# A change to a kernel

A Trainium2 kernel in raw Bass. Each change is traced through the code before it is run; then its result is given, and at the end why.

## The inputs

From the reference program:

~~~python
D_MODEL = 1024
BATCH = 1
SEQ = 512
DEPTH = 1
GRID_W = 64
CTX_LEN = 256
MIX_WIDTH = D_MODEL
POOL_WIDTH = MIX_WIDTH // 2
N_POOL_GROUPS = 4
POOL_GROUP_DIM = POOL_WIDTH // N_POOL_GROUPS
POOL_WINDOWS = (2, 4, 8, 16)
ATTN_WIDTH = MIX_WIDTH - POOL_WIDTH
N_HEADS = 8
HEAD_DIM = ATTN_WIDTH // N_HEADS
NA_KH = 8
NA_KW = 16
NA_QB = 16
NA_KB = 32
NA_NCB = GRID_W // NA_QB
D_FF = 4 * D_MODEL
N_MOD = 6
EPS = 1e-6
N_MEM = 256
MLA_HEADS = 4
QK_NOPE = 128
QK_ROPE = 64
QK_HEAD = QK_NOPE + QK_ROPE
V_HEAD = 128
Q_LORA = 384
KV_LORA = 256
ROPE_THETA = 10000.0
Q_BLOCK = 128
HG_HEADS = 4
HG_DK = 128
HG_DV = 128
HG_CHUNK = 64
MEM_HEADS = 4
MEM_HEAD_DIM = 128
MLA_WIDTH = MLA_HEADS * V_HEAD
HG_KWIDTH = HG_HEADS * HG_DK
HG_WIDTH = HG_HEADS * HG_DV
MEM_WIDTH = MEM_HEADS * MEM_HEAD_DIM
MIX_WIDTH_2 = MLA_WIDTH + HG_WIDTH + MEM_WIDTH
D_FF_2 = -(-8 * D_MODEL // (3 * 256)) * 256
IN_WIDTH = Q_LORA + KV_LORA + QK_ROPE + 2 * HG_KWIDTH + 2 * HG_WIDTH + MEM_WIDTH
def setup_inputs(seed=0):
    out = dict(first_inputs(seed))
    for name, value in second_inputs(seed + 1).items():
        if name != "x":
            out[name + "_2"] = value
    return out
def setup_inputs(seed=0):
    import zlib
    import numpy as np
    out = dict(_drawn_inputs(seed))
    spreads = {}
    factors = {'rpb': 8.0,
     'q_a_norm_2': 3.98,
     'mla_q_norm_2': 4.108,
     'mla_k_norm_2': 4.073,
     'hg_lb_logits_2': 8.0,
     'hg_out_norm_2': 4.307,
     'mem_q_norm_2': 3.57,
     'mla_out_norm_2': 3.622,
     'mem_out_norm_2': 3.83,
     'norm_ffn_2': 2.766}
    for name, (base, spread) in spreads.items():
        noise = np.random.default_rng([zlib.crc32(name.encode()), seed]).standard_normal(out[name].shape)
        drawn = base * np.exp(spread * noise) if base else spread * noise
        out[name] = __import__('jax').numpy.asarray(drawn.astype(out[name].dtype))
    for name, factor in factors.items():
        out[name] = (out[name] * factor).astype(out[name].dtype)
    return out
~~~

## The kernel

This version passes the check below. Parts that the changes do not touch are left out, as marked.

~~~python
import itertools
from collections import namedtuple
import numpy as np
import concourse.bass as bass
from concourse import mybir
F32 = mybir.dt.float32
F32R = mybir.dt.float32r
U8 = mybir.dt.uint8
I32 = mybir.dt.int32
ALU = mybir.AluOpType
ACT = mybir.ActivationFunctionType
AX = mybir.AxisListType.X
EPS = 1e-6
# ... lines 14 to 20 stand in the diff
def _vec_layout():
    at = 0
    for name, n in (("b_mod", 48), ("g_pre_mix", 8), ("g_post_mix", 8), ("g_pre_mlp", 8), ("g_post_mlp", 8),
                    ("pool_scale", 4), ("norm_mix_2", 8), ("norm_mem_2", 8), ("q_a_norm_2", 3),
# ... lines 25 to 32 left out
WIDE = {"w_in": (12, 16), "w_mem_kv_2": (4, 8), "w_in_2": (14, 18), "w_ukv_2": (4, 8)}
HALF = {"w_mlp_out": 16, "w_down_2": 11, "w_out_2": 4}
def plan_weights():
    plan = []
    def tile(name, m, ks, raw=False):
# ... lines 38 to 40 left out
    def group(tiles, ks):
        plan.extend((name, k, m, False) for k in ks for name, m in tiles)
# ... lines 43 to 45 left out
    for sec in range(2, 6):
# ... lines 47 to 54 left out
        tile("w_out", m, range(8))
# ... lines 56 to 61 left out
            tile("w_mlp_in", 16 * half + m, range(8))
# ... lines 63 to 94 left out
def _wide(name, m):
    lo, hi = WIDE.get(name, (0, 0))
    return lo <= m < hi
def _tables():
    place, split, count, final = {}, {}, [], {}
    for at, b in enumerate(PLAN):
# ... lines 101 to 106 left out
    for at, b in enumerate(PLAN):
        here = False
        if b and not b[3] and not (_wide(b[0], b[2]) and (b[2] - WIDE[b[0]][0]) % 4 != 3):
            here = final[b[0], b[2], b[1] // HALF.get(b[0], 32)] == at or (at + 1) % CB == 0 or at + 1 == len(PLAN) or PLAN[at + 1] is None
        n += here
        raised.append(here)
        count.append(n)
    return place, split, count, raised
# ... lines 115 to 123 stand in the diff
    return COUNT[PLACE[name, k, m]]
def chunk_done(i):
    return COUNT[SPLIT_AT[i] * CB + CB - 1]
def number(name, k, m):
    return SPLIT[PLACE[name, k, m] // CB]
# ... lines 129 to 133 left out
        self.engine, self.met = engine, {}
    def wait_ge(self, sem, value):
        if value > self.met.get(sem.name, 0):
            self.engine.wait_ge(sem, value)
            self.met[sem.name] = value
# ... lines 139 to 162 left out
ADD_V = before(x=4, c=7, m=7, h3=7)
ADD_G = before(y=7, f=7, lat=3, om=3, x2=10)
HI = before(first=16, mix=8, hm=8, h2=8, b=32, h3=8, lat=5, ml=4, h4=8, fb=22)
MULT = before(hc=8, h2=8)
FULL = before(first=16, hm=8, h2=8)
# ... lines 168 to 184 left out
NEAR, MEM0, LAT0, MEM1, LAT1 = 16, 32, 48, 16, 32
# ... lines 186 to 197 left out
KS = (0, 64, 192, 256)
def _banks():
    of, n = {}, 0
    def turn(*tiles):
        nonlocal n
        for t in tiles:
            of[t] = n % 7
            n += 1
# ... lines 206 to 214 stand in the diff
    turn(*(("w_in_2", m) for m in (10, 11, 12, 13, 6, 7, 8, 9)), *(("vt", i) for i in range(4)))
    n = 0
    beside = [("w_in_2", m) for m in BESIDE] + [("rope", 2)] + [("w_uq_2", m) for m in (4, 5, 0, 1)]
    beside += [("rope", 0), ("w_uq_2", 2), ("rope", 1), ("w_uq_2", 3)]
    beside += [("w_ukv_2", m) for m in range(4)] + [("vl", 0), ("vl", 1), ("part", 0), ("part", 1), ("vl", 2), ("vl", 3)]
# ... lines 220 to 223 left out
    for half in range(2):
        for m in range(11):
            turn(("w_gate_2", 11 * half + m), ("w_up_2", 11 * half + m))
        turn(*(("w_down_2", 8 * half + m) for m in range(8)))
    return of
BANK = _banks()
def build(nc, xt, xn, ctxt, memt, pos, wall, vec, cst, invc, hmask, rpbw, poolw, out):
# ... lines 231 to 237 stand in the diff
        return nc.alloc_sbuf_tensor_at(name, shape, dt, offset=base + offset)
    xT = at("xT", 0, [128, 8, 512])
    hH = at("hH", 16 * K, [128, 8, 512], F32R)
    hL = at("hL", 32 * K, [128, 8, 512], F32R)
    raw = [at("raw", (48 + 4 * i) * K, [128, CB * 128]) for i in range(NRAW)]
    wH = [at("wH", (64 + 4 * i) * K, [128, CB * 128], F32R) for i in range(NHL)]
    wL = [at("wL", (76 + 4 * i) * K, [128, CB * 128], F32R) for i in range(NHL)]
    tm = [at("tmp", (88 + 2 * i) * K, [128, 512]) for i in range(4)]
    rs = [at("rs", (96 + 2 * i) * K, [128, 512]) for i in range(2)]
    acc = [at("acc", (100 + 2 * i) * K, [128, 512]) for i in range(2)]
# ... lines 248 to 250 left out
    ones = at("ones", t0 + 5312, [128, 128])
    mod = at("mod", t0 + 5824, [128, 48, 2])
    coef = at("coef", t0 + 6208, [128, 5, 8])
# ... lines 254 to 256 left out
    R = t0 + 6656
    macc = [at("macc", R + (88 + 4 * i) * K, [128, 1024]) for i in range(2)]
# ... lines 259 to 263 left out
    vE = at("vE", R + 16 * K, [128, 4, 512])
    xc = vE[:, :, :].rearrange("p a (b t) -> p (a b) t", t=256)
    qT = at("qT", R + 24 * K, [128, 4, 512])
    kT = at("kT", R + 32 * K, [128, 4, 512])
    kcT = at("kcT", R + 40 * K, [128, 4, 256])
    vO = at("vO", R + 44 * K, [128, 3, 512])
    vC = at("vC", R + 50 * K, [128, 2, 512])
# ... lines 271 to 277 stand in the diff
    xsq = at("xsq", R, [128, 8, 512])
    pa = [at("pa", Q + 2112 * i, [128, 528]) for i in range(2)]
    icn = at("icn", Q + 4224, [128, 4, 512])
    pw = at("pw", Q + 4224 + 8 * K, [128, 4, 128])
    bra = [at("bra", Q + 2880 * i, [128, 720]) for i in range(2)]
# ... lines 283 to 289 left out
    xm = at("xm", R + 24 * K, [128, 8, 256])
    hmH = at("hmH", R + 32 * K, [128, 8, 256], F32R)
    hmL = at("hmL", R + 40 * K, [128, 8, 256], F32R)
# ... lines 293 to 296 left out
    Z = R + 30 * K
# ... lines 298 to 300 left out
    hm = at("hm", Z + 32 * K, [128, 8, 128], U8)
# ... lines 302 to 329 left out
    banks = nc.alloc_psum_tensor("bank", [128, 8, 512], F32)
    bank = [banks[:, i, :] for i in range(8)]
    STAT = bank[7]
# ... lines 333 to 335 left out
    def vcs(name):
        p, n = VEC[name]
        return vecs[:, p:p + n]
# ... lines 339 to 361 left out
    def tensor_program():
        pe = Queue(nc.tensor)
        matmul, transpose = nc.tensor.matmul, nc.tensor.transpose
        freed = [None] * 8
        def claim(b):
            if freed[b]:
                pe.wait_ge(*freed[b])
            return bank[b]
        def weights(name, k, m, width=1):
# ... lines 371 to 373 left out
            lo, hi = p % CB * 128, (p % CB + width) * 128
# ... lines 375 to 379 left out
        def tile(name, m, ks, outs, part=None):
            for n, k in enumerate(ks):
                if part is not None and n not in part:
                    continue
                w_h, w_l, raise_ = weights(name, k, m)
                for o, x in outs:
                    x_h, x_l, sem, value = x(k)
                    pe.wait_ge(sem, value)
# ... lines 388 to 398 stand in the diff
                        mm.then_inc(s.product, 1)
                    if beside is not None:
                        beside(k, m)
        def rows(name, m0, ks, tokens, outs, beside=None):
            for n, k in enumerate(ks):
                w_h, w_l, raise_ = weights(name, k, m0, 4)
                for x, o in zip(tokens, outs):
# ... lines 406 to 409 left out
                    mm = matmul(o, x_l, w_h, start=False, stop=n == len(ks) - 1)
                if raise_:
                    mm.then_inc(s.product, 1)
                if beside is not None:
                    beside(k)
        def statistic(name, parts, n=512):
            o = claim(7)
            for i, (sq, lo, hi) in enumerate(parts):
                mm = matmul(o[:, 0:n], ones[lo:hi, :], sq, start=i == 0, stop=i == len(parts) - 1)
            mm.then_inc(s.summed, 1)
            freed[7] = s.root, logged(name)
        def scores(a, i, parts):
            o = claim(a.sc(i))
            for lhsT, rhs, c0, c1, first, last in parts:
                mm = matmul(o[:, c0:c1], lhsT, rhs, start=first, stop=last)
            mm.then_inc(s.scores, 1)
            freed[a.sc(i)] = s.expd, a.base + i + 1
        def turn(a, i):
            o = claim(a.pt(i))
            pe.wait_ge(s.scaled, a.base + i + 1)
            for c in range(0, a.w(i), 128):
                mm = transpose(o[:, c:c + 128], a.P[i % 3][:, c:c + 128], ident)
            mm.then_inc(s.turned, 1)
            freed[a.pt(i)] = s.turned_sb, a.base + i + 1
        def weigh(a, i, o, values):
            pe.wait_ge(s.turned_sb, a.base + i + 1)
            for n, v in enumerate(values):
                mm = matmul(o, v, a.PT[i % 2][:, 128 * n:128 * n + 128], start=n == 0, stop=n == len(values) - 1)
            mm.then_inc(s.weighed, 1)
        def first_rows(p):
            quarter, half = divmod(p, 2)
            place = ROW_PLACE[p]
            pe.wait_ge(row_in[place], 16 * row_turn(p))
            pe.wait_ge(s.silu_c, 1)
            pe.wait_ge(s.mod_row, quarter)
            for i in range(4):
                mm = matmul(bank[6][32 * i:32 * i + 32, :], cond[:, 4 * half + i, :],
                            rows_[place][:, i // 2, 512 * (i % 2):512 * (i % 2) + 512], start=half == 0, stop=half == 1)
            mm.then_inc(s.mod_mm, 1)
        def first_columns(quarter):
            o = claim(7)
            pe.wait_ge(s.sel, 3)
            pe.wait_ge(s.mod_row, quarter + 1)
            for j in range(4):
                mm = matmul(o[:, 2 * j:2 * j + 2], mrow[quarter % 2][:, 128 * j:128 * j + 128], sel[:, 2, :], start=True,
# ... lines 455 to 467 stand in the diff
            pe.wait_ge(s.add_v, ADD_V.x + j // 2 + 1)
            mm = matmul(o, ones[:, :], xsq[:, j, :], start=j == 0, stop=j == 6)
        mm.then_inc(s.summed, 1)
        freed[7] = s.root, logged("x")
# ... lines 472 to 477 left out
        freed[6] = s.mod_row, 4
        def X1(k):
# ... lines 480 to 482 left out
        def other_quarters(k, m):
# ... lines 484 to 487 left out
            if (k, m) in ((0, 5), (2, 5), (3, 5)):
                first_columns(1 + (0, 2, 3).index(k))
            if (k, m) == (3, 0):
# ... lines 491 to 497 stand in the diff
            if m >= 6:
                tile("w_in", m, range(8), [(claim(BANK["w_in", m]), X1)])
            freed[BANK["w_in", m]] = s.q, m - 3
# ... lines 501 to 515 left out
        def first_scores(k):
            if k == 6:
                near_scores(0)
        def value_rows_of_first():
# ... lines 520 to 526 stand in the diff
            pe.wait_ge(s.q, p + 1)
            pe.wait_ge(s.k, 2 * p + 2)
            outs = [claim(b), claim(b + 1)]
            q_ = [qT[64 * e:64 * e + 64, p, 128 * nb:128 * nb + 128] for e in range(2)]
            for e in range(2):
                matmul(outs[e][:, 0:256], q_[e], kT[64 * e:64 * e + 64, p, ks:ks + 256], start=True, stop=True)
            for e in range(2):
                matmul(outs[e][:, 256:512], q_[e], kcT[64 * e:64 * e + 64, p, :], start=True, stop=True
                       ).then_inc(s.scores, 1)
                freed[b + e] = s.expd, 2 * i + e + 1
        def near_turn(i):
            for e in range(2):
                o = claim(2 + e)
                pe.wait_ge(s.scaled, 2 * i + e + 1)
                for c in range(0, 512, 128):
                    mm = transpose(o[:, c:c + 128], P1[i % 3][:, e, c:c + 128], ident)
                mm.then_inc(s.turned, 1)
                freed[2 + e] = s.turned_sb, 2 * i + e + 1
        def near_values(i):
            p, nb = divmod(i, 4)
            ks, b = KS[nb], near_sum(i)
            if nb == 0:
                claim(b)
            pe.wait_ge(s.v_a, 3)
            pe.wait_ge(s.v_v, 3)
            if ks % 128:
                pe.wait_ge(s.vo_in, 96)
            pe.wait_ge(s.turned_sb, 2 * i + 2)
            local = [(vE, ks // 128 + n) if ks % 128 == 0 else (vO, (ks - 64) // 128 + n) for n in range(2)]
            for n, (v, row) in enumerate(local + [(vC, 0), (vC, 1)]):
                for e in range(2):
                    h = 2 * p + e
                    mm = matmul(bank[b][64 * e:64 * e + 64, 128 * nb:128 * nb + 128], v[:, row, 64 * h:64 * h + 64],
                                PT1[i % 2][:, e, 128 * n:128 * n + 128], start=n == 0, stop=n == 3)
                    if n == 3:
                        mm.then_inc(s.weighed, 1)
# ... lines 563 to 592 stand in the diff
            if (k, m) == (1, 3):
# ... lines 594 to 600 stand in the diff
        sums = claim(7)
        def residual_sums(k):
            pe.wait_ge(s.sq, SQ.xt + k + 1)
            matmul(sums, ones[:, :], tm[2 + k % 2][:, :], start=k == 0, stop=k == 7).then_inc(s.xt_sum, 1)
        rows("w_mem_kv_2", 4, range(8), tokens(hmH, hmL, XM, 2), outs, residual_sums)
        freed[7] = s.root, logged("pre_mlp")
        for i in range(2):
            freed[BANK["mem_v", i]] = s.v_mem, i + 1
        def X2(k):
            return hH[:, k, :], hL[:, k, :], s.rest_g if k % 2 else s.rest_v, REST.h2 + k // 2 + 1
# ... lines 611 to 617 stand in the diff
            for m in ms:
                tile("w_mlp_in", m, range(8), [(claim(BANK["w_mlp_in", m]), X2)])
                freed[BANK["w_mlp_in", m]] = s.relu, m + 1
            def XB(k):
                return bH[:, k % 16, :], bL[:, k % 16, :], s.lo, LO.b + k + 1
            for m in range(8):
# ... lines 624 to 626 left out
                if half == 0 and m < 4:
                    pe.wait_ge(s.mk_sq, m + 1)
                    statistic(f"mk{m}", [(tm[3][:, 0:256], 0, 128)], 256)
        pe.wait_ge(s.add_g, ADD_G.f + 7)
        statistic("post_mlp", [(acc[0][:, :], 0, 128)])
# ... lines 632 to 638 stand in the diff
            b = BANK["w_in_2", 6 + h]
            tile("w_in_2", 6 + h, range(8), [(claim(b), X3)])
            freed[b] = s.q_raw, h + 1
            if h == 0:
                pe.wait_ge(s.add_v, ADD_V.h3 + 7)
# ... lines 644 to 650 left out
        def recurrence(which):
            ee, aa, px = EE[which], AA[which], PX[which]
            for n, h in enumerate((which, which + 2)):
                mm0, cp0, g0, v0, a0 = 11 * n, 8 * n, 10 * n, 5 * n, 3 * n
                def level(j, lhs, rhs):
                    b = next(ring)
                    o = claim(b)
                    for c in range(4):
                        d = slice(128 * c, 128 * c + 128)
                        mm = matmul(o[:, d], lhs[:, d], rhs[:, d], start=True, stop=True)
                    mm.then_inc(r_mm[which], 1)
# ... lines 662 to 678 left out
                for c in range(3):
                    mm = transpose(o[:, 128 * c:128 * c + 128], ek[:, 128 * c:128 * c + 128], ident)
                mm.then_inc(r_mm[which], 1)
# ... lines 682 to 688 left out
                for c in range(3):
                    d = slice(128 * c, 128 * c + 128)
                    mm = matmul(o[:, d], ek[:, d], vt[:, c, 128 * h:128 * h + 128], start=True, stop=True)
# ... lines 692 to 698 left out
                for c in range(4):
                    d = slice(128 * c, 128 * c + 128)
                    mm = matmul(o[:, d], vt[:, c, 128 * h:128 * h + 128], aa[:, d], start=True, stop=c == 0)
                    if c:
                        mm = matmul(o[:, d], px[:, 0, 128 * (c - 1):128 * c], eq[:, d], start=False, stop=True)
# ... lines 704 to 731 left out
        def value_rows(n):
            outs = [claim(BANK["vl", 2 * n + i]) for i in range(2)]
            for k in range(2):
# ... lines 735 to 737 left out
                for i, o in enumerate(outs):
                    t = slice(256 * n + 128 * i, 256 * n + 128 * i + 128)
                    mm = products(o, x_h[:, t], x_l[:, t], w_h, w_l, k == 0, k == 1)
# ... lines 741 to 751 left out
        def dense(d):
# ... lines 753 to 770 left out
            elif d < 30:
                j = d - 28
                if j == 0:
                    o = claim(7)
                    pe.wait_ge(s.root, rooted("lk"))
                    for i in range(4):
                        mm = matmul(o[:, i:i + 1], rs[0][0:1, 128 * i:128 * i + 128], ones[0:1, 0:1], start=True,
# ... lines 778 to 857 left out
        for m in range(8):
            tile("w_out_2", m, range(4), [(claim(BANK["w_out_2", m]), MM)])
            freed[BANK["w_out_2", m]] = s.x2_s, m + 1
            if m == 0:
                pe.wait_ge(s.add_g, ADD_G.x2 + 3)
                statistic("ol", [(acc[0][:, :], 0, 128)])
        def X4(k):
            return gH[:, k, :], gL[:, k, :], s.lo, LO.h4 + k + 1
        for half in range(2):
# ... lines 867 to 873 stand in the diff
                    freed[BANK[name, m]] = (s.ga if name == "w_gate_2" else s.gu), m + 1
                ms = ms[2:]
            for m in ms:
                tile("w_gate_2", m, range(8), [(claim(BANK["w_gate_2", m]), X4)])
# ... lines 878 to 886 left out
    def scalar_program():
# ... lines 888 to 891 left out
        def ahead(name, k, m, chunks=NHL):
            nonlocal split_n
            while split_n < reach(name, k, m, chunks):
                i = split_n
                c = SPLIT_AT[i]
                n = sum(b is not None for b in PLAN[c * CB:c * CB + CB]) * 128
                act.wait_ge(raw_in[i % NRAW], 16 * (i // NRAW + 1))
                if i >= NHL:
                    act.wait_ge(s.product, chunk_done(i - NHL))
                activation(wH[i % NHL][:, 0:n], raw[i % NRAW][:, 0:n], ACT.Copy).then_inc(s.w_hi, 1)
                split_n += 1
# ... lines 903 to 905 left out
        def copy(dst, src, sem, scale=None):
            if scale is None:
                activation(dst, src, ACT.Copy).then_inc(sem, 1)
            else:
                activation(dst, src, ACT.Copy, scale=scale).then_inc(sem, 1)
        def root(name, features, dst, n=512, from_=None):
            if from_ is None:
                act.wait_ge(s.summed, summed(name))
            else:
                act.wait_ge(*from_)
            activation(dst[:, 0:n], STAT[:, 0:n], ACT.Ln, bias=eps[:, 0:1], scale=1.0 / features).then_inc(s.root, 1)
            act.wait_ge(s.root, logged(name))
            activation(dst[:, 0:n], dst[:, 0:n], ACT.Exp, scale=-0.5).then_inc(s.root, 1)
# ... lines 919 to 1012 left out
        def near_turned(i):
            act.wait_ge(s.weighed, max(0, 2 * i - 2))
            for e in range(2):
                act.wait_ge(s.turned, 2 * i + e + 1)
                copy(PT1[i % 2][:, e, :], bank[2 + e], s.turned_sb)
        def near_out(i):
            p, nb = divmod(i, 4)
            if nb == 3:
                act.wait_ge(s.weighed, 2 * i + 2)
                activation(hH[:, 4 + p, :].rearrange("p (r c) -> p c r", c=64),
                           bank[near_sum(i)].rearrange("p (c r) -> p c r", r=8), ACT.Copy).then_inc(s.hi, 1)
        act.wait_ge(s.mod_acc, 24)
# ... lines 1025 to 1037 stand in the diff
                g = i // 2
                act.wait_ge(s.pool_y, g + 1)
                copy(hH[:, g, :], up[:, g, 0:512], s.hi)
# ... lines 1041 to 1047 stand in the diff
            if m == 0:
                act.wait_ge(s.summed, summed("x"))
                square(acc[0][:, :], b, s.y_sq)
            else:
                t = 2 + m % 2
# ... lines 1053 to 1060 stand in the diff
                act.wait_ge(s.summed, summed("ctx"))
                square(acc[1][:, 0:256], xm[:, 0, :], s.m_sq)
            else:
                t = 2 + j % 2
# ... lines 1065 to 1077 stand in the diff
            if k == 2:
                root("mix", 1024, rs[1])
        for k in range(8):
            ahead("w_mem_kv_2", k, 4)
# ... lines 1082 to 1084 left out
            act.wait_ge(s.add_v, ADD_V.m + 7)
            act.wait_ge(s.add_g, ADD_G.y + 7)
            square(tm[t][:, :], xT[:, k, :], s.sq)
            held[t] = s.xt_sum, k + 1
            if k % 2:
                m = k // 2
                act.wait_ge(s.product, done("w_mem_kv_2", 7, m))
                copy(kM[:, m, :], bank[BANK["w_mem_kv_2", m]][:, 0:256], s.k_mem)
        act.wait_ge(s.full, FULL.hm + 8)
        root("pre_mlp", 1024, rs[0], from_=(s.xt_sum, 8))
        act.wait_ge(s.product, done("w_out", 7, 7))
        for j in range(8):
            act.wait_ge(s.mult, MULT.h2 + j + 1)
            activation(hH[:, j, :], tm[j % 2][:, :], ACT.Identity, bias=mod[:, 24 + j, 0:1],
                       scale=coef[:, 3, j:j + 1]).then_inc(s.hi, 1)
        act.wait_ge(s.product, done("w_mem_kv_2", 7, 7))
        for i in range(2):
            copy(vM[:, i, :], bank[BANK["mem_v", i]], s.v_mem)
        def hidden(m):
            act.wait_ge(s.product, done("w_mlp_in", 7, m))
            act.wait_ge(s.lo, LO.b + max(0, m - 2))
            if m < 3:
                act.wait_ge(s.rest_g, REST.h2 + 4)
# ... lines 1108 to 1110 left out
            activation(t, bank[BANK["w_mlp_in", m]], ACT.Relu).then_inc(s.relu, 1)
# ... lines 1112 to 1431 left out
    def vector_program():
        dve = Queue(nc.vector)
        tt, ts, stt = nc.vector.tensor_tensor, nc.vector.tensor_scalar, nc.vector.scalar_tensor_tensor
        late_n = 0
        def rest(low, src, high, sem):
            tt(low, src, high.bitcast(F32), ALU.subtract).then_inc(sem, 1)
        def late_rows(n):
            nonlocal late_n
            for _ in range(n):
                (sec, k), pair = divmod(late_n, 8), FIRST + late_n // 2
                place = ROW_PLACE[pair]
                w, sums = rows_[place][:, late_n % 2, :], macc[sec % 2][:, :]
                dve.wait_ge(row_in[place], 16 * row_turn(pair))
                dve.wait_ge(s.silu_c, 2)
                ck = cc[:, 2 * k:2 * k + 1]
                if k == 0:
                    dve.wait_ge(s.mod_sum, max(0, sec - 1))
                    ts(sums, w, ck, None, ALU.mult).then_inc(s.mod_acc, 1)
                else:
# ... lines 1451 to 1459 stand in the diff
                s.biased, 1)
        def normalize(a, i):
            g, w, sm = a.base + i, a.w(i), small[i % 6]
# ... lines 1463 to 1466 left out
        nc.vector.memset(ones[:, :], 1.0).then_inc(s.ones, 1)
        nc.vector.memset(eps[:, :], EPS).then_inc(s.ones, 1)
        nc.vector.memset(cond[:, :, :], 0.0).then_inc(s.ones, 1)
        for j in range(0, 8, 2):
            dve.wait_ge(s.sq, SQ.x + j + 2)
            tt(xsq[:, j, :], xsq[:, j, :], xsq[:, j + 1, :], ALU.add).then_inc(s.add_v, 1)
        dve.wait_ge(s.ident_in, 16)
        for i in range(2):
            tt(sel[:, i, :], ident[:, 64 * i:64 * i + 2], ident[:, 64 * i + 32:64 * i + 34], ALU.add).then_inc(s.sel, 1)
        dve.wait_ge(s.sel, 2)
        tt(sel[:, 2, :], sel[:, 0, :], sel[:, 1, :], ALU.add).then_inc(s.sel, 1)
# ... lines 1478 to 1482 left out
        def first_coefficients(quarter):
            f0 = 2 * quarter
            dve.wait_ge(s.mod_col, quarter + 1)
            tt(view(mod[:, f0, :], 0, [[16, 2], [2, 2], [1, 2]]),
               STAT[:, 0:8].rearrange("p (s j c) -> p s j c", j=2, c=2),
               view(vcs("b_mod"), f0, [[8, 2], [1, 2], [0, 2]]), ALU.add).then_inc(s.mod_ab, 1)
            dve.wait_ge(s.mod_ab, quarter + 1)
            stt(out=view(coef[:, 0, f0:f0 + 2], 0, [[8, 2], [1, 2]]),
                in0=view(mod[:, 8 + f0, :], 0, [[1, 2], [2, 2]]), scalar=1.0,
                in1=view(vcs("g_pre_mix"), f0, [[0, 2], [1, 2]]), op0=ALU.add, op1=ALU.mult).then_inc(s.coef_a, 1)
        def scaled(j):
            tt(xq[:, j, :], xq[:, j, :], rs[0][:, :], ALU.mult).then_inc(s.x_scaled, 1)
        def first_norm(quarter):
# ... lines 1496 to 1498 left out
            for i in range(2):
                j = 2 * quarter + i
                dve.wait_ge(s.rest_g if i else s.rest_v, REST.first + n)
                ts(tm[i][:, :], xq[:, j, :], coef[:, 0, j:j + 1], mod[:, j, 0:1], ALU.mult, ALU.add).then_inc(s.full, 1)
# ... lines 1503 to 1550 left out
        def window(g):
# ... lines 1552 to 1556 left out
            while step < w:
                o = pa[i % 2][:, 0:length - step]
                dve.wait_ge(s.pooled, n)
                tt(o, src[:, 0:length - step], src[:, step:length], ALU.add).then_inc(s.pooled, 1)
# ... lines 1561 to 1576 left out
        def near_top(i):
            p, nb = divmod(i, 4)
            o = banks[:, near_bank(i):near_bank(i) + 2, :]
            dve.wait_ge(s.scores, 2 * i + 2)
            dve.wait_ge(s.bias, 6 * p + 6)
            tt(o[:, :, 0:256], o[:, :, 0:256], bms[p % 2][:, :, (0, 1, 1, 2)[nb], :], ALU.add).then_inc(s.biased, 1)
            dve.wait_ge(s.biased, i + 1)
            nc.vector.tensor_reduce(small[i % 6][:, 0:2], o, AX, ALU.max, negate=True).then_inc(s.top, 1)
        def near_normalize(i):
            sm = small[i % 6]
            dve.wait_ge(s.expd, 2 * i + 2)
            nc.vector.reciprocal(sm[:, 4:6], sm[:, 2:4]).then_inc(s.recip, 1)
            dve.wait_ge(s.recip, i + 1)
            for e in range(2):
                ts(P1[i % 3][:, e, :], P1[i % 3][:, e, :], sm[:, 4 + e:5 + e], None, ALU.mult).then_inc(s.scaled, 1)
        def near_low(p):
            dve.wait_ge(s.hi, HI.mix + MIXED[4 + p])
            rest(hL[:, 4 + p, :].rearrange("p (r c) -> p c r", c=64),
# ... lines 1595 to 1625 stand in the diff
                if j >= 2:
                    dve.wait_ge(s.rest_g if j % 2 else s.rest_v, REST.hm + j // 2)
                stt(out=tm[j % 2][:, 0:256], in0=xm[:, j, :], scalar=vc("norm_mem_2", j), in1=rs[0][:, 0:256],
                    op0=ALU.mult, op1=ALU.mult).then_inc(s.full, 1)
            if j and j % 2:
# ... lines 1631 to 1636 stand in the diff
        for j in range(8):
            dve.wait_ge(s.y, j + 1)
            stt(out=y[:, j, :], in0=y[:, j, :], scalar=coef[:, 2, j:j + 1], in1=rs[1][:, :], op0=ALU.mult,
                op1=ALU.mult).then_inc(s.post, 1)
            dve.wait_ge(s.post, 2 * j + 1)
            tt(xT[:, j, :], xT[:, j, :], y[:, j, :], ALU.add).then_inc(s.post, 1)
        dve.wait_ge(s.root, rooted("pre_mlp"))
        dve.wait_ge(s.rest_g, REST.hm + 4)
        for j in range(9):
            if j < 8:
                if j >= 2:
                    dve.wait_ge(s.rest_g if j % 2 else s.rest_v, REST.h2 + j // 2)
                tt(tm[j % 2][:, :], xT[:, j, :], rs[0][:, :], ALU.mult).then_inc(s.mult, 1)
            if j:
                i = j - 1
                t = tm[i % 2][:, :]
                dve.wait_ge(s.hi, HI.h2 + i + 1)
                dve.wait_ge(s.mult, MULT.h2 + i + 1)
                ts(t, t, coef[:, 3, i:i + 1], mod[:, 24 + i, 0:1], ALU.mult, ALU.add).then_inc(s.full, 1)
                if i % 2 == 0:
                    dve.wait_ge(s.full, FULL.h2 + i + 1)
                    rest(hL[:, i, :], t, hH[:, i, :], s.rest_v)
        def angles():
# ... lines 1660 to 1667 left out
            dve.wait_ge(s.mod_sum, 4)
# ... lines 1669 to 1671 left out
            ts(nn, ang, 1.0 / TWO_PI, MAGIC, ALU.mult, ALU.add).then_inc(s.angle, 1)
            dve.wait_ge(s.angle, 2)
            ts(nn, nn, MAGIC, None, ALU.subtract).then_inc(s.angle, 1)
            for n, c in enumerate((C1, C2, C3)):
                dve.wait_ge(s.angle, 3 + n)
                stt(out=ang, in0=nn, scalar=-c, in1=ang, op0=ALU.mult, op1=ALU.add).then_inc(s.angle, 1)
            dve.wait_ge(s.angle, 6)
            ts(nn, ang, TWO_PI / 4, None, ALU.add).then_inc(s.angle, 1)
# ... lines 1680 to 1993 left out
    def gpsimd_program():
        pool = Queue(nc.gpsimd)
        tt = nc.gpsimd.tensor_tensor
        split_n = 0
        def ahead(name, k, m, chunks=NHL):
            nonlocal split_n
            while split_n < reach(name, k, m, chunks):
                i = split_n
                c = SPLIT_AT[i]
                n = sum(b is not None for b in PLAN[c * CB:c * CB + CB]) * 128
                pool.wait_ge(s.w_hi, i + 1)
                tt(wL[i % NHL][:, 0:n], raw[i % NRAW][:, 0:n], wH[i % NHL][:, 0:n].bitcast(F32),
                   ALU.subtract).then_inc(s.w_lo, 1)
                split_n += 1
        def rest(low, src, high, sem):
            tt(low, src, high.bitcast(F32), ALU.subtract).then_inc(sem, 1)
        def add_squares(sums, j, there, first):
            pool.wait_ge(there, first + j + 1)
            tt(sums, sums, tm[2 + j % 2][:, :], ALU.add).then_inc(s.add_g, 1)
        def first_rest(which, j):
            low, high = (hL[:, j, :], hH[:, j, :]) if which == "x" else (hcL[:, j, :], hcH[:, j, :])
            n = normed(which, j)
            pool.wait_ge(s.full, FULL.first + 2 * n + 2)
            pool.wait_ge(s.hi, HI.first + 2 * n + 2)
# ... lines 2018 to 2031 left out
        pool.wait_ge(s.hi, HI.first + 2 * n + 2)
        pool.wait_ge(s.full, FULL.first + 2 * n + 2)
# ... lines 2034 to 2042 left out
        def bias(h):
            pool.wait_ge(bias_in[h % 2], 16 * (h // 2 + 1))
            pool.wait_ge(s.cst_in, 16)
            if h >= 4:
                pool.wait_ge(s.biased, 4 * (h // 2 - 1))
            for n, j0 in enumerate((16, 8, 0)):
                src = bra[h % 2][:, :].rearrange("p (j f) -> p j f", f=15)[:, 16 - j0:48 - j0, 0:8][:, ::-1, ::-1]
                tt(bms[h // 2 % 2][:, h % 2, n, :].rearrange("p (j f) -> p j f", f=8), src,
                   cs[:, O_NA + 256 * n:O_NA + 256 * n + 256].rearrange("p (j f) -> p j f", f=8),
                   ALU.add).then_inc(s.bias, 1)
        pool.wait_ge(s.pool_mm, 4)
        bias(0)
# ... lines 2055 to 2082 stand in the diff
            ahead("w_mem_kv_2", k, 4)
        for j in (1, 3, 5, 7):
            pool.wait_ge(s.full, FULL.h2 + j + 1)
            pool.wait_ge(s.hi, HI.h2 + j + 1)
            rest(hL[:, j, :], tm[1][:, :], hH[:, j, :], s.rest_g)
        for half in range(2):
# ... lines 2089 to 2092 left out
            for m in range(8):
                for k in range(16 * half, 16 * half + 16):
                    ahead("w_mlp_out", k, m)
                if half and m:
                    if m > 1:
                        pool.wait_ge(s.add_g, ADD_G.f + m - 1)
                    add_squares(acc[0][:, :], m, s.sq, SQ.f)
        for j in range(8):
            if j % 2:
                pool.wait_ge(s.post2, j + 1)
                tt(xT[:, j, :], xT[:, j, :], y[:, j, :], ALU.add).then_inc(s.add2_g, 1)
# ... lines 2104 to 2229 left out
    def sync_program():
        sp = Queue(nc.sync)
        def bias_load(h):
            if h >= 2:
                sp.wait_ge(s.bias, 3 * (h - 1))
            nc.sync.dma_start(bra[h % 2][:, :], rpbw[h]).then_inc(bias_in[h % 2], 16)
        def rows_load(*pairs):
            for p in pairs:
# ... lines 2238 to 2240 left out
                elif q is not None:
                    sp.wait_ge(s.mod_acc, 2 * (q - FIRST) + 2)
                nc.sync.dma_start(rows_[ROW_PLACE[p]][:, :, :], wall[2 * p:2 * p + 2].rearrange("c p n -> p c n")
                                  ).then_inc(row_in[ROW_PLACE[p]], 16)
# ... lines 2245 to 2260 left out
        first_v, first_out = number("w_in", 0, 12), number("w_out", 0, 0)
        first_f = number("w_in_2", 0, 10)
        for i in range(5, len(SPLIT)):
            if i == first_v + NRAW:
                sp.wait_ge(s.pool_mm, 4)
# ... lines 2266 to 2279 stand in the diff
                sp.wait_ge(s.mod_acc, 24)
                nc.sync.dma_start(xT[:, :, :], xn).then_inc(s.xn_in, 16)
            if i == first_out + NRAW + NHL:
                sp.wait_ge(s.weighed, 32)
                rows_load(20, 21, 22, 23)
            if i == first_f + NRAW:
                sp.wait_ge(s.lo, LO.b + 32)
                for n in range(2):
                    nc.sync.dma_start(tm[n][:, :], hmask[:, 4 * n:4 * n + 4, :].rearrange("p l t -> p (l t)")
                                      ).then_inc(row_in[n], 16)
# ... lines 2290 to 2350 left out
    mats.update(w_in_2=w2, w_uq_2=uq, w_ukv_2=ukv)
# ... lines 2352 to 2392 left out
~~~

## The check

Each version is built for the chip and then run in the instruction-level simulator with its race detector on. The run must end, and the outputs must be finite and agree with the reference within bounds. A version can fail by a data race, a semaphore race, a deadlock, NaN or inf, wrong values, a read of memory that it has not written, or a refusal by the build. The simulator fills memory that was never written with NaN and refuses most reads of bytes that still belong to an earlier tile. The race detector takes semaphore waits and drains, with what follows from them, as order. Queue order serves between TensorE's matmuls and transposes, except in the row-tile case below; on another engine it does not order a compute instruction's write after an earlier compute instruction's read, whatever the distance. It also counts as data races, when nothing orders them, two engines on one PSUM bank and 32-partition quadrant, reads included; two matmuls from different row tiles of one tiling mode into one bank and quadrant; and two Pool instructions in which different Q7 cores both read or both write the same 16 partitions, the cores being counted from each operand's start partition. A wait on an engine's compute instruction covers its earlier compute instructions. Most reads of SBUF or PSUM bytes last written under another tensor's name are refused, padding included.

## Change 1, to the kernel above

~~~diff
--- before.py
+++ after.py
@@ -14,7 +14,7 @@
 NEG = -1e30
 NRAW = 4
 NHL = 3
-NROW = 4
+NROW = 5
 CB = 8
 BESIDE = (22, 23, 24, 25, 0, 1, 2, 3, 4, 5, 18, 19, 20, 21)
 VEC = {}
@@ -115,9 +115,9 @@
 PLACE, SPLIT, COUNT, RAISED = _tables()
 SPLIT_AT = list(SPLIT)
 FIRST, PAIRS = 8, 24
-ROW_PLACE = [p % NROW if p < 20 else 2 + p % 2 for p in range(PAIRS)]
+ROW_PLACE = [p % 4 if p < 20 else (2, 4)[p % 2] for p in range(PAIRS)]
 def row_turn(p):
-    return ROW_PLACE[:p + 1].count(ROW_PLACE[p])
+    return sum(min(q, 3) == min(ROW_PLACE[p], 3) for q in ROW_PLACE[:p + 1])
 def row_ahead(p):
     return max((q for q in range(p) if ROW_PLACE[q] == ROW_PLACE[p]), default=None)
 def done(name, k, m):
@@ -206,9 +206,10 @@
     turn(*(("w_in", m) for m in range(8)))
     for m in range(8, 12):
         turn(("w_in", m), ("ctx", m), ("pool", m - 8))
-    n = 0
-    turn(*(("w_out", m) for m in range(8)))
-    turn(*(("w_mem_kv_2", m) for m in range(4)), ("mem_v", 0), ("mem_v", 1))
+    of.update((("w_out", m), b) for m, b in enumerate((6, 0, 4, 5, 1, 2, 3, 6)))
+    of.update((("w_mem_kv_2", m), b) for m, b in enumerate((0, 4, 5, 1)))
+    of.update((("mem_v", i), 2 + i) for i in range(2))
+    n = 4
     for half in range(2):
         turn(*(("w_mlp_in", 16 * half + m) for m in range(16)))
         turn(*(("w_mlp_out", 8 * half + m) for m in range(8)))
@@ -231,7 +232,7 @@
     s = Signals(*[nc.alloc_semaphore(f"s_{n}") for n in SIGNALS])
     raw_in = (s.raw0, s.raw1, s.raw2, s.raw3)
     bias_in = (s.bias0_in, s.bias1_in)
-    row_in = (s.rows0, s.rows1, s.rows2, s.rows3)
+    row_in = (s.rows0, s.rows1, s.rows2, s.rows3, s.rows3)
     K = 1024
     base = 16512
     def at(name, offset, shape, dt=F32):
@@ -271,7 +272,7 @@
     up = at("up", R + 54 * K, [128, 4, 528])
     Q = R + 54 * K + 8448
     xq = at("xq", Q, [128, 8, 512])
-    rows_ = [at("rows", at_, [128, 2, CB * 128]) for at_ in (0, 8 * K, Q + 18176, R + 46 * K)]
+    rows_ = [at("rows", at_, [128, 2, CB * 128]) for at_ in (0, 8 * K, Q + 18176, R + 46 * K, R)]
     mrow = [at("mrow", R + (24 + 2 * i) * K, [128, 512]) for i in range(2)]
     cond = at("cond", R + 28 * K, [128, 8, 32])
     sel = at("sel", R + 29 * K, [128, 3, 2])
@@ -388,11 +389,12 @@
                     mm = products(o, w_h, w_l, x_h, x_l, n == 0, n == len(ks) - 1)
                 if raise_:
                     mm.then_inc(s.product, 1)
-        def group(tiles, ks, x, outs, beside=None):
+        def group(tiles, ks, x, beside=None, width=512):
             for n, k in enumerate(ks):
                 x_h, x_l, sem, value = x(k)
                 pe.wait_ge(sem, value)
-                for (name, m), o in zip(tiles, outs):
+                for name, m in tiles:
+                    o = (bank[BANK[name, m]] if n else claim(BANK[name, m]))[:, 0:width]
                     w_h, w_l, raise_ = weights(name, k, m)
                     mm = products(o, w_h, w_l, x_h, x_l, n == 0, n == len(ks) - 1)
                     if raise_:
@@ -455,13 +457,15 @@
                             stop=True)
             mm.then_inc(s.mod_col, 1)
             freed[7] = s.mod_ab, quarter + 1
-        def late_columns(sec):
+        def late_columns(*secs):
             o = claim(7)
-            pe.wait_ge(s.mod_acc, 8 * (sec - 1))
-            for j in range(8):
-                mm = matmul(o[:, j:j + 1], macc[sec % 2][:, 128 * j:128 * j + 128], ones[:, 0:1], start=True, stop=True)
-            mm.then_inc(s.mod_sum, 1)
-            freed[7] = s.mod_late, sec - 1
+            for i, sec in enumerate(secs):
+                pe.wait_ge(s.mod_acc, 8 * (sec - 1))
+                for j in range(8):
+                    mm = matmul(o[:, 8 * i + j:8 * i + j + 1], macc[sec % 2][:, 128 * j:128 * j + 128], ones[:, 0:1],
+                                start=True, stop=True)
+                mm.then_inc(s.mod_sum, 1)
+            freed[7] = s.mod_late, secs[-1] - 1
         pe.wait_ge(s.ones, 3)
         o = claim(7)
         for j in range(0, 8, 2):
@@ -491,7 +495,7 @@
                 pe.wait_ge(s.add_v, ADD_V.c + 7)
                 statistic("ctx", [(acc[1][:, 0:256], 0, 128)], 256)
         first = [("w_in", m) for m in range(6)]
-        group(first, range(8), X1, [claim(BANK[t]) for t in first], other_quarters)
+        group(first, range(8), X1, other_quarters)
         for m in range(4):
             freed[BANK["w_in", m]] = s.u, m + 1
         for m in range(4, 8):
@@ -520,7 +524,7 @@
             outs = [claim(i) for i in range(6)]
             rows("w_in", 12, range(8), tokens(hH, hL, X1, 4) + tokens(hcH, hcL, XC, 2), outs, first_scores)
             for i in range(6):
-                freed[i] = (s.v_a if i % 2 else s.v_v), (2, 2, 3, 3, 1, 1)[i]
+                freed[i] = (s.v_a if i % 2 else s.v_v), (3, 3, 2, 2, 1, 1)[i]
         def near_scores(i):
             p, nb = divmod(i, 4)
             ks, b = KS[nb], near_bank(i)
@@ -563,30 +567,39 @@
             if nb == 3:
                 freed[b] = s.attended, p + 1
         value_rows_of_first()
-        for i in range(NEAR + 3):
-            if 0 < i < NEAR:
-                near_scores(i)
-            if 0 <= i - 2 < NEAR:
-                near_turn(i - 2)
-            if 0 <= i - 3 < NEAR:
+        near_scores(1)
+        near_turn(0)
+        near_scores(2)
+        near_values(0)
+        for i in range(3, NEAR):
+            near_scores(i)
+            near_turn(i - 2)
+            if i > 3:
                 near_values(i - 3)
         def MX(k):
             return hH[:, k, :], hL[:, k, :], *((s.mix, k + 1) if k < 4 else (s.attended, k - 3))
-        def late_sums(k, m):
-            if k < 2 and m == 3:
-                late_columns(3 + k)
-        group([("w_out", m) for m in range(4)], range(8), MX, [claim(BANK["w_out", m]) for m in range(4)],
-              late_sums)
+        def drain(k, m):
+            if (k, m) == (0, 1):
+                near_turn(NEAR - 2)
+                near_values(NEAR - 3)
+            if (k, m) == (0, 3):
+                near_turn(NEAR - 1)
+                near_values(NEAR - 2)
+            if (k, m) == (1, 3):
+                near_values(NEAR - 1)
+            if (k, m) == (2, 1):
+                late_columns(3, 4)
+            if (k, m) == (5, 3):
+                pe.wait_ge(s.add_v, ADD_V.m + 7)
+                statistic("mem", [(acc[1][:, 0:256], 0, 128)], 256)
+        group([("w_out", m) for m in range(4)], range(8), MX, drain)
         for m in range(4):
             freed[BANK["w_out", m]] = s.y_sq, m + 1
         for m in range(4, 8):
             tile("w_out", m, range(8), [(claim(BANK["w_out", m]), MX)])
             freed[BANK["w_out", m]] = s.y_sq, m + 1
-            if m == 4:
+            if m == 6:
                 late_columns(5)
-            if m == 5:
-                pe.wait_ge(s.add_v, ADD_V.m + 7)
-                statistic("mem", [(acc[1][:, 0:256], 0, 128)], 256)
         def XM(k):
             return hmH[:, k, :], hmL[:, k, :], s.rest_g if k % 2 else s.rest_v, REST.hm + k // 2 + 1
         def mixer_statistic(k, m):
@@ -594,7 +607,7 @@
                 pe.wait_ge(s.add_g, ADD_G.y + 7)
                 statistic("mix", [(acc[0][:, :], 0, 128)])
         kv = [("w_mem_kv_2", m) for m in range(4)]
-        group(kv, range(8), XM, [claim(BANK[t])[:, 0:256] for t in kv], mixer_statistic)
+        group(kv, range(8), XM, mixer_statistic, 256)
         for m in range(4):
             freed[BANK["w_mem_kv_2", m]] = s.k_mem, m + 1
         outs = [claim(BANK["mem_v", i]) for i in range(2)]
@@ -611,7 +624,7 @@
         for half in range(2):
             ms = [16 * half + m for m in range(16)]
             if half == 0:
-                group([("w_mlp_in", m) for m in ms[:4]], range(8), X2, [claim(BANK["w_mlp_in", m]) for m in ms[:4]])
+                group([("w_mlp_in", m) for m in ms[:4]], range(8), X2)
                 for m in ms[:4]:
                     freed[BANK["w_mlp_in", m]] = s.relu, m + 1
                 ms = ms[4:]
@@ -632,7 +645,7 @@
         def X3(k):
             return hH[:, k, :], hL[:, k, :], s.lo, LO.h3 + k + 1
         fs = [("w_in_2", m) for m in (10, 11, 12, 13)]
-        group(fs, range(8), X3, [claim(BANK[t]) for t in fs])
+        group(fs, range(8), X3)
         for h in range(4):
             freed[BANK[fs[h]]] = s.f_raw, h + 1
         for h in range(4):
@@ -867,7 +880,7 @@
             ms = [11 * half + m for m in range(11)]
             if half == 0:
                 tiles = [("w_gate_2", 0), ("w_up_2", 0), ("w_gate_2", 1), ("w_up_2", 1)]
-                group(tiles, range(8), X4, [claim(BANK[t]) for t in tiles])
+                group(tiles, range(8), X4)
                 pe.wait_ge(s.add_g, ADD_G.x2 + 10)
                 statistic("ffn", [(acc[1][:, :], 0, 128)])
                 for name, m in tiles:
@@ -1025,13 +1038,15 @@
         near_exponent(0)
         act.wait_ge(s.product, done("w_in", 7, 15))
         copy(vC[:, 1, :], bank[5], s.v_a)
+        copy(vE[:, 3, :], bank[3], s.v_a)
         copy(vE[:, 1, :], bank[1], s.v_a)
-        copy(vE[:, 3, :], bank[3], s.v_a)
         for i in range(NEAR + 3):
+            if i == 1:
+                near_turned(0)
+            if 0 < i - 2 < NEAR:
+                near_turned(i - 2)
             if 0 < i < NEAR:
                 near_exponent(i)
-            if 0 <= i - 2 < NEAR:
-                near_turned(i - 2)
             if 0 <= i - 3 < NEAR:
                 near_out(i - 3)
             if i % 2 == 1 and i < 8:
@@ -1041,7 +1056,6 @@
             if i in (5, 9, 13):
                 ahead("w_out", (i - 5) // 4, 0, 1)
         def mixer_tile(m):
-            ahead("w_out", 7, m)
             act.wait_ge(s.product, done("w_out", 7, m))
             b = bank[BANK["w_out", m]]
             copy(y[:, m, :], b, s.y)
@@ -1053,8 +1067,6 @@
                 room(t)
                 square(tm[t][:, :], b, s.y_sq)
                 held[t] = s.add_g, ADD_G.y + m
-        for m in range(4):
-            mixer_tile(m)
         act.wait_ge(s.mem_in, 16)
         for j in range(8):
             if j == 0:
@@ -1065,13 +1077,13 @@
                 room(t)
                 square(tm[t][:, 0:256], xm[:, j, :], s.m_sq)
                 held[t] = s.add_v, ADD_V.m + j
-        for m in range(4, 8):
+        ahead("w_out", 7, 0, 1)
+        root("mem", 1024, rs[0], 256)
+        for j in range(8):
+            act.wait_ge(s.full, FULL.hm + j + 1)
+            copy(hmH[:, j, :], tm[j % 2][:, 0:256], s.hi)
+        for m in range(8):
             ahead("w_out", 7, m)
-            if m == 5:
-                root("mem", 1024, rs[0], 256)
-                for j in range(8):
-                    act.wait_ge(s.full, FULL.hm + j + 1)
-                    copy(hmH[:, j, :], tm[j % 2][:, 0:256], s.hi)
             mixer_tile(m)
         for k in range(0, 8, 2):
             ahead("w_mem_kv_2", k, 0)
@@ -1451,9 +1463,9 @@
                     dve.wait_ge(s.mod_acc, late_n)
                     stt(out=sums, in0=w, scalar=ck, in1=sums, op0=ALU.mult, op1=ALU.add).then_inc(s.mod_acc, 1)
                 late_n += 1
-        def late_vector(sec):
+        def late_vector(sec, at_=0):
             dve.wait_ge(s.mod_sum, sec - 1)
-            tt(mod[:, 8 * sec:8 * sec + 8, 0], STAT[:, 0:8], vcs("b_mod")[:, 8 * sec:8 * sec + 8],
+            tt(mod[:, 8 * sec:8 * sec + 8, 0], STAT[:, at_:at_ + 8], vcs("b_mod")[:, 8 * sec:8 * sec + 8],
                ALU.add).then_inc(s.mod_late, 1)
         def top(a, i):
             nc.vector.tensor_reduce(small[i % 6][:, 0:1], bank[a.sc(i)][:, 0:a.w(i)], AX, ALU.max, negate=True).then_inc(
@@ -1595,31 +1607,26 @@
                  bank[near_sum(4 * p)].rearrange("p (c r) -> p c r", r=8),
                  hH[:, 4 + p, :].rearrange("p (r c) -> p c r", c=64), s.attended)
         near_top(0)
+        near_normalize(0)
         dve.wait_ge(s.product, done("w_in", 7, 15))
         dve.wait_ge(s.mod_acc, 24)
         nc.vector.tensor_copy(vC[:, 0, :], bank[4]).then_inc(s.v_v, 1)
+        nc.vector.tensor_copy(vE[:, 2, :], bank[2]).then_inc(s.v_v, 1)
         nc.vector.tensor_copy(vE[:, 0, :], bank[0]).then_inc(s.v_v, 1)
-        nc.vector.tensor_copy(vE[:, 2, :], bank[2]).then_inc(s.v_v, 1)
-        for i in range(NEAR + 3):
-            if 0 < i < NEAR:
+        for i in range(1, NEAR + 4):
+            if i < NEAR:
                 near_top(i)
-            if 0 <= i - 1 < NEAR:
+            if 0 < i - 1 < NEAR:
                 near_normalize(i - 1)
-            if i > 2 and i % 4 == 2:
+            if i % 4 == 3 and i > 3:
                 near_low(i // 4 - 1)
-        late_vector(3)
-        late_vector(4)
-        late_rows(8)
-        dve.wait_ge(s.mod_late, 3)
-        tt(coef[:, 2, :], mod[:, 16:24, 0], vcs("g_post_mix"), ALU.mult).then_inc(s.coef_b, 1)
-        stt(out=coef[:, 3, :], in0=mod[:, 32:40, 0], scalar=1.0, in1=vcs("g_pre_mlp"), op0=ALU.add,
-            op1=ALU.mult).then_inc(s.coef_b, 1)
         for j in range(1, 8):
             dve.wait_ge(s.m_sq, j + 1)
             if j > 1:
                 dve.wait_ge(s.add_v, ADD_V.m + j - 1)
             tt(acc[1][:, 0:256], acc[1][:, 0:256], tm[2 + j % 2][:, 0:256], ALU.add).then_inc(s.add_v, 1)
-        late_vector(5)
+        late_vector(3)
+        late_vector(4, 8)
         dve.wait_ge(s.root, rooted("mem"))
         for j in range(9):
             if j < 8:
@@ -1631,6 +1638,12 @@
                 dve.wait_ge(s.hi, HI.hm + j)
                 dve.wait_ge(s.full, FULL.hm + j)
                 rest(hmL[:, j - 1, :], tm[0][:, 0:256], hmH[:, j - 1, :], s.rest_v)
+        late_rows(8)
+        dve.wait_ge(s.mod_late, 3)
+        tt(coef[:, 2, :], mod[:, 16:24, 0], vcs("g_post_mix"), ALU.mult).then_inc(s.coef_b, 1)
+        stt(out=coef[:, 3, :], in0=mod[:, 32:40, 0], scalar=1.0, in1=vcs("g_pre_mlp"), op0=ALU.add,
+            op1=ALU.mult).then_inc(s.coef_b, 1)
+        late_vector(5)
         dve.wait_ge(s.root, rooted("mix"))
         dve.wait_ge(s.coef_b, 2)
         dve.wait_ge(s.xn_in, 16)
@@ -2055,28 +2068,31 @@
         bias(1)
         for k in range(8):
             ahead("w_in", k, 12)
+        bias(2)
+        bias(3)
         for i in range(NEAR + 3):
             if i % 2 == 1 and i < 8:
                 g = i // 2
                 pool.wait_ge(s.hi, HI.mix + MIXED[g])
                 rest(hL[:, g, :], up[:, g, 0:512], hH[:, g, :], s.mix)
-            if i % 4 == 1 and i < 12:
+            if i in (5, 9):
                 bias(i // 2 + 2)
                 bias(i // 2 + 3)
+            if i == NEAR:
+                pool.wait_ge(s.scores, 2 * NEAR)
+                nc.gpsimd.dma_start(xm[:, :, :], memt).then_inc(s.mem_in, 16)
             if i in (5, 9, 13):
                 ahead("w_out", (i - 5) // 4, 0, 1)
-        pool.wait_ge(s.weighed, 32)
-        nc.gpsimd.dma_start(xm[:, :, :], memt).then_inc(s.mem_in, 16)
-        ahead("w_out", 7, 3)
-        for m in range(1, 8):
+        ahead("w_out", 7, 0, 1)
+        for j in (1, 3, 5, 7):
+            pool.wait_ge(s.hi, HI.hm + j + 1)
+            rest(hmL[:, j, :], tm[1][:, 0:256], hmH[:, j, :], s.rest_g)
+        for m in range(8):
             ahead("w_out", 7, m)
-            if m == 5:
-                for j in (1, 3, 5, 7):
-                    pool.wait_ge(s.hi, HI.hm + j + 1)
-                    rest(hmL[:, j, :], tm[1][:, 0:256], hmH[:, j, :], s.rest_g)
-            if m > 1:
-                pool.wait_ge(s.add_g, ADD_G.y + m - 1)
-            add_squares(acc[0][:, :], m, s.y_sq, 0)
+            if m:
+                if m > 1:
+                    pool.wait_ge(s.add_g, ADD_G.y + m - 1)
+                add_squares(acc[0][:, :], m, s.y_sq, 0)
         for k in range(8):
             ahead("w_mem_kv_2", k, 0)
         for k in range(8):
@@ -2266,14 +2282,14 @@
                 bias_load(0)
                 bias_load(1)
             if i == first_out + 2:
+                bias_load(2)
+                bias_load(3)
                 sp.wait_ge(s.v_a, 3)
                 sp.wait_ge(s.v_v, 3)
                 for n in range(3):
                     for h in range(2):
                         nc.sync.dma_start(vO[64 * h:64 * h + 64, n, :],
                                           vE[64 - 64 * h:128 - 64 * h, n + h, :]).then_inc(s.vo_in, 16)
-                bias_load(2)
-                bias_load(3)
             if i == first_out + NRAW:
                 for h in range(4, 8):
                     bias_load(h)
~~~

### Trace

1. The hunks, in order.
- `NROW` 5; `ROW_PLACE` for pairs 20..23 becomes 2,4,2,4; `row_turn` counts places 3 and 4 together; `row_in[4]` is `s.rows3`.
- Banks: `w_out` 6,0,4,5,1,2,3,6; `w_mem_kv_2` 0,4,5,1; `mem_v` 2,3; `w_mlp_in` starts at bank 4.
- `rows_[4]` sits at `R`, 8 KiB.
- `group` claims each bank at its first product; five call sites adapted.
- `late_columns(*secs)` writes bank 7, columns `8*i+j`; `late_vector(4, 8)` reads columns 8:16.
- Value-row copies reordered on ScalarE and VectorE; `freed` table (3,3,2,2,1,1).
- TensorE attention reordered; its tail moves into `drain`, inside the `w_out` group.
- ScalarE: memory squares, `root("mem")` and `hmH` copies come before all `mixer_tile` calls.
- VectorE: `near_normalize(0)` earlier, `near_low` later, `late_rows(8)` after the `hm` norm.
- Pool: `bias(2)`, `bias(3)` earlier; `xm` DMA waits `s.scores` 32; `hmL` rests earlier.
- Sync: `bias_load(2)`, `(3)` earlier.

2. Row places. Pairs 3,7,11,15,19 use place 3, so `row_turn(21)`=6 and `row_turn(23)`=7: waits of 96 and 112 on `rows3`. Place 2 gives turns 6 and 7 for pairs 20 and 22. Can two loads on `rows3` be in flight together? Pair 21 follows `sp.wait_ge(s.mod_acc, 24)`, which covers pair 19's rows; pair 23 has `q`=21 and waits `mod_acc` 2·13+2=28. The counts are therefore unambiguous. The branch before `elif q is not None` is left out.

3. `rows_[4]` spans R..R+8K and is loaded after `s.weighed` 32. Old place 3 (R+46K..54K) is abandoned because `hmL` (R+40K..48K) is now written earlier. `xsq` at R was consumed by `statistic` x at the start. The other tenants of R..R+16K are in lines left out.

4. Value copies. ScalarE order is bank 5, 3, 1 (`v_a` 1,2,3); VectorE order is bank 4, 2, 0 (`v_v` 1,2,3). The table gives bank 0→3, 1→3, 2→2, 3→2, 4→1, 5→1, which matches. `near_turn(0)` claims banks 2 and 3 behind `v_v` 2 and `v_a` 2. `near_values` still waits for 3 on both.

5. Attention cycle check. TensorE order: scores1, turn0, scores2, values0, scores3, turn1, scores4, turn2, values1. ScalarE order: exp0, copies, turned0, exp1, exp2, turned1, exp3, turned2, exp4. `near_turned(0)` needs turn0, which needs `scaled` 2 from `near_normalize(0)`, now placed before the VectorE copies and needing only exp0. `near_turned(i-2)` waits `weighed` 2i-6, that is values(i-4), issued in TensorE trip i-1. For i=17, turned15 needs values13, issued at drain (0,1). No cycle forms. `near_exponent`, `near_bank` and `near_sum` are left out; `first_scores` runs while banks 0..5 are open, so scores 0 sits on 6 and 7.

6. Bias. `bias(2)` waits `bias_in[0]` 32; `bias_load(2)` waits `s.bias` 3, raised by `bias(0)` earlier on Pool. Is the load placed behind a split that needs Pool past `bias(2)`? It is issued before split `first_out+2`; split `first_out+1` reuses the raw slot of `first_out-3`, a `w_in` chunk handled before `bias(2)`. `bias(2)` writes `bms[1]` for the first time under that name; the placement of `bms` is in lines left out.

7. `w_out` banks against the tail. Banks 2 and 3 carry turn14 and turn15, and go only to m=5,6, claimed behind `turned_sb` 31 and 32. The group avoids bank 1, consistent with head pair 3 summing there; m=4 claims it behind `attended` 4. Banks 6, 0, 4, 5 are claimed lazily at k=0 behind `expd` or `attended`. `MX(7)` needs `attended` 4 from `near_low(3)` at VectorE trip 19, after values15 at (1,3). Does `near_low` at trips 7, 11, 15, 19 block? It waits `hi` from `near_out(3)` at ScalarE trip 6, which needs values3 from TensorE trip 6; both are reachable.

8. `xm` load. `xm` covers R+24K..32K, exactly `qT`, read only by scores; `s.scores` 32 is scores15's last increment. `hmH` covers R+32K..40K (`kT`), written after `mem_in`. `hmL` covers R+40K..48K, over `kcT` and `vO[:, 0:2]`, which values read up to i=14 (`ks`=192). Its writes follow `rooted("mem")`, from the statistic at (5,3), after values15 on TensorE. That wait orders them.

9. Weight splits during the group. ScalarE calls `ahead` in-loop at i=5,9,13 with `chunks=1`, then calls `ahead("w_out", 7, 0, 1)` after the memory squares. The group holds 32 blocks, four chunks if aligned: k 0-1, 2-3, 4-5, 6-7. The in-loop calls reach k=0,1,2. The statistic at (5,3) needs the k=4,5 chunk, split in `ahead(7,0,1)`; the k=6,7 chunk needs `product` of k≤1, behind drain. ScalarE has finished its tail by then, and the squares need only `mem_in` and `add_v`. `late_columns(3, 4)` at (2,1) needs `mod_acc` 16 and 24, already met. `reach` is left out, and so are parts of `plan_weights`, so alignment is not confirmed.

10. Bank 7. `late_columns(3, 4)` raises `mod_sum` after section 3's eight matmuls, then writes columns 8:16 of the same bank for section 4. `late_vector(3)` has one wait, `dve.wait_ge(s.mod_sum, sec - 1)`, value 2, and reads `STAT[:, 0:8]`. `mod_sum` is 1 after section 2, 2 after section 3, 3 after section 4. Is the read ordered after section 4's matmuls by something else?

11. VectorE waits before `late_vector(3)`: the attention loop, last `near_low(3)`, known through `hi` to `weighed` 32, values15 at (1,3). Then `m_sq` up to 8. ScalarE's waits before those squares are `mem_in` (from `scores` 32), `summed("ctx")` and `room(t)`. All of these name TensorE instructions before (2,1). `late_rows` waited `mod_sum` max(0, sec-1), but its remaining eight rows now come afterwards, and the earlier ones precede (2,1). So the read is ordered after section 3 only. The Trainium skill, "PSUM — Partial Sum Buffer", states that different addresses in one bank and quadrant still collide between engines. Both accesses cover all 128 partitions of bank 7. The section 4 matmuls and the VectorE read of columns 0:8 are unordered in both directions. In the old code `claim(7)` for section 4 waited `mod_late` 2; that wait went with the merge.

12. Later places. `statistic("mem")` claims bank 7 behind `mod_late` 3, after `late_vector(4, 8)`. `late_columns(5)` at m=6 needs `mod_acc` 32; `rows_load(20..23)` sits at `first_out+7` and needs `late_rows`, which follow the `hm` norm and need no later split. `late_rows` for section 5 waits `mod_sum` 3 or more before overwriting `macc[1]`. `w_mem_kv_2` banks 0,4,5,1 wait `y_sq` 2..5; `mem_v` 6,7.

13. Weighing. No cycle appears in the printed lines up to drain (2,1). The bank 7 conflict of steps 10 and 11 holds by the order of waits alone, on every schedule. A deadlock or a tenant conflict in unseen lines (steps 3, 6, 9) is only possible. The run should stop on a data race between `late_vector(3)` and the section 4 matmuls.

Verdict before the run: it fails with a data race (chance of passing: 9 in 100).

### Result

The version failed with a data race.

~~~text
PsumBankConflict: PSUM bank conflict (core 0): DVE READ(bank) and the earlier PE WRITE(bank) both use PSUM bank 7, partitions 0-31, and nothing orders them: the earlier instruction is PE instruction #962 and engine DVE is only synchronized with PE instructions through #954.
Prior Instruction I-1835 :  PE Matmult out=[dt.float32@bank_set+3599:[[4096, 128], [1, 1]]] in=[dt.float32@ones_72_set:[[128, 128], [1, 1]], dt.float32@macc_83_set+896:[[1024, 128], [1, 128]]] start_tensor_calc=True stop_tensor_calc=True tile_size=(128, 128) tile_position=(0, 0)  update:S[s_mod_sum]++1
Current Instruction I-9693 : DVE TensorTensor wait:S[s_mod_sum]>=2 out=[dt.float32@mod_73_set+48:[[96, 128], [2, 8]]] in=[dt.float32@bank_set+3584:[[4096, 128], [1, 8]], dt.float32@vecs_71_set+24:[[155, 128], [1, 8]]] op=AluOpType.add  update:S[s_mod_late]++1
~~~

## Trying a fix

Steps 10 and 11 found this. PE #962 is the last of section 4's matmuls from `late_columns(3, 4)`, writing bank 7 column 15 (3599 − 3584). The DVE read of columns 0:8 is `late_vector(3)`, whose `mod_sum` wait of 2 covers PE only through #954. It must wait for `mod_sum` 3.

~~~diff
--- before.py
+++ after.py
@@ -1626,4 +1626,5 @@
                 dve.wait_ge(s.add_v, ADD_V.m + j - 1)
             tt(acc[1][:, 0:256], acc[1][:, 0:256], tm[2 + j % 2][:, 0:256], ALU.add).then_inc(s.add_v, 1)
+        dve.wait_ge(s.mod_sum, 3)
         late_vector(3)
         late_vector(4, 8)
~~~

Count 3 comes with #962, so both reads of bank 7 follow every matmul of the merged pair, and the next claim of that bank still waits for `mod_late` 3. Between sections 3 and 4 TensorE waits only for `mod_acc` 24, which VectorE has raised before its attention loop, so no cycle is added. What remains is a fault that this one hid: tenants of the memory at `R`, or the split order, both resting partly on lines left out. Chance of passing: 77 in 100.

The patched version passed the check.

The run confirms that waiting for `mod_sum` 3 before `late_vector(3)` removes the conflict, and that no further fault stopped the check; the patched version was not run on a chip. The patch cures the fault and keeps the merged claim. It gives up only the overlap of that read with section 4's matmuls, which the bank rule forbids. The fear about `R` and the split order rested on left-out lines.

## Why change 1 failed

The deciding rule is in the Trainium skill, "PSUM — Partial Sum Buffer": two engines must be ordered per bank and 32-partition quadrant, even on disjoint columns. Before the change each section had its own `claim(7)`, so section 4 waited for `s.mod_late` 2, which the read of section 3 raises.

A chip is exposed too (not run): if the read overlaps section 4's matmuls, that page gives a `PSUM_COLLISION` error and wrong read data, a smaller share of it for a small read than for a whole-bank read.

The trace in hindsight. Steps 10 and 11 decided it, with the right pair, the wait value 2 and the lost `mod_late` 2.

False: step 1, "five call sites adapted"; six `group` calls change. Step 12, "`late_rows` for section 5 waits `mod_sum` 3 or more"; `late_n` 24 gives `sec` 3, so the line itself asks for 2, the count after section 3's read of `macc[1]`. The order that the step claims still holds, because VectorE has already waited for 3: at `late_vector(4, 8)` in the failing version, and just before `late_vector(3)` in the patched version.

Steps 3, 5, 6, 7 and 9 rested on left-out lines (tenants of `R` and `bms[1]`, `near_bank`, `near_sum`, `reach`); step 7's "behind `expd` or `attended`" was a guess. The patched version leaves those lines unchanged and passed, which settles these doubts for the simulator. No second fault appeared.

To carry over. When two results that took turns in one PSUM bank are merged under one claim at disjoint columns, check that each matmul into that bank and quadrant is ordered against the first read, also those into other columns: either the reader's wait value covers it, or it waits for that read, as section 4 did before the change.
